# A change to a kernel

A Trainium2 kernel in Tile for eight cores. Each change is traced through the code before it is run; then its result is given, and at the end why.

## The inputs

From the reference program:

~~~python
D_MODEL = 1024
BATCH = 1
SEQ = 1024
DEPTH = 1
GLA_HEADS = 4
GLA_DK = D_MODEL // (2 * GLA_HEADS)
GLA_DV = D_MODEL // GLA_HEADS
GLA_RANK = 16
GLA_TAU = 16.0
GLA_CHUNK = 64
MLSTM_HEADS = 4
MLSTM_INNER = D_MODEL
MLSTM_DH = MLSTM_INNER // MLSTM_HEADS
MLSTM_CONV = 4
MLSTM_BLOCK = 4
MLSTM_NBLK = MLSTM_INNER // MLSTM_BLOCK
MLSTM_CHUNK = 64
FOX_HEADS = 8
FOX_DH = D_MODEL // FOX_HEADS
FOX_QBLOCK = 128
N_BRANCH = 3
D_FF = ((8 * D_MODEL // 3 + 255) // 256) * 256
FFN_CONV = 3
EPS = 1e-6
IN_SPLITS = (
    GLA_HEADS * GLA_DK, GLA_HEADS * GLA_DK, GLA_HEADS * GLA_DV, GLA_RANK, GLA_HEADS * GLA_DV,
    MLSTM_INNER, MLSTM_INNER,
    FOX_HEADS * FOX_DH, FOX_HEADS * FOX_DH, FOX_HEADS * FOX_DH, FOX_HEADS, FOX_HEADS * FOX_DH,
    N_BRANCH * D_MODEL,
)
N_IN = sum(IN_SPLITS)
kernel_name = 'hybrid_gla_mlstm_fox_convffn'
_first_inputs = setup_float32
_narrow_inputs = setup_float32
~~~

The reference program's inputs, by name, type and shape, before any split over the cores:

~~~text
x: bfloat16 [1, 1024, 1024]
norm_mix: bfloat16 [1, 1024]
w_in: bfloat16 [1, 1024, 12312]
b_gate: bfloat16 [1, 3, 1024]
gla_w_lr: bfloat16 [1, 16, 512]
gla_b_lr: bfloat16 [1, 512]
gla_norm: bfloat16 [1, 1024]
mlstm_conv_w: bfloat16 [1, 4, 1024]
mlstm_conv_b: bfloat16 [1, 1024]
mlstm_wq: bfloat16 [1, 256, 4, 4]
mlstm_wk: bfloat16 [1, 256, 4, 4]
mlstm_wv: bfloat16 [1, 256, 4, 4]
mlstm_w_i: bfloat16 [1, 3072, 4]
mlstm_b_i: bfloat16 [1, 4]
mlstm_w_f: bfloat16 [1, 3072, 4]
mlstm_b_f: bfloat16 [1, 4]
mlstm_skip: bfloat16 [1, 1024]
mlstm_norm: bfloat16 [1, 1024]
fox_b_f: bfloat16 [1, 8]
w_branch: bfloat16 [1, 3, 1024, 1024]
w_out: bfloat16 [1, 1024, 1024]
norm_ffn: bfloat16 [1, 1024]
ffn_w_up: bfloat16 [1, 1024, 5632]
ffn_conv_w: bfloat16 [1, 3, 5632]
ffn_conv_b: bfloat16 [1, 5632]
ffn_w_down: bfloat16 [1, 2816, 1024]
norm_final: bfloat16 [1024]
~~~

## The kernel

This version passes the check below. Parts that the changes do not touch are left out, as marked.

~~~python
import numpy as np
import concourse.bass as bass
from concourse import mybir
from concourse.kernels.custom_comms.mesh import (
    tile_mesh_allgather_device,
    tile_mesh_alltoall_device,
)
F32 = mybir.dt.float32
BF = mybir.dt.bfloat16
ACT = mybir.ActivationFunctionType
ALU = mybir.AluOpType
AX = mybir.AxisListType
GROUPS = [list(range(8))]
P = 128
S = 1024
NB = 8
HALF = 512
TT = 130
EPS = 1e-6
C_GQ, C_GK, C_GV, C_GLR, C_GR = 0, 512, 1024, 2048, 2064
C_MX, C_MZ = 3088, 4112
C_FQ, C_FK, C_FV, C_FF, C_FOG, C_GATE = 5136, 6160, 7184, 8208, 8216, 9240
NTM = 273
NFF = 22
GJ = 2
NG = NFF // GJ
def input_shard_spec():
    return {}
def kernel(tc, ins, outs):
    nc = tc.nc
    out = outs[0]
    out2 = out[0] if len(out.shape) == 3 else out
    V, A, G, T, SP = nc.vector, nc.scalar, nc.gpsimd, nc.tensor, nc.sync
    pid = nc.sync.partition_id()
    own = SP.snap(pid * P)
# ... lines 36 to 41 stand in the diff
    zrow[0] = 0.0
    halo_tab = nc.inline_tensor(zrow, name="halo_tab")
    from contextlib import ExitStack
# ... lines 45 to 54 stand in the diff
        return ps.tile(shape, dt, tag="pp", name=name)
    def ptb(shape, dt=F32, name="pb"):
        return psb.tile(shape, dt, tag="pb", name=name)
    identf = const.tile([P, P], F32, name="identf")
    G.memset(identf[:], 1.0)
    G.affine_select(out=identf[:], in_=identf[:], compare_op=ALU.is_equal, fill=0.0, base=0,
                    pattern=[[-1, P]], channel_multiplier=1)
    ident = const.tile([P, P], BF, name="ident")
    G.tensor_copy(ident[:], identf[:])
    onesf = const.tile([P, P], F32, name="onesf")
    G.memset(onesf[:], 1.0)
    ones = const.tile([P, P], BF, name="ones")
    G.memset(ones[:], 1.0)
    trif = const.tile([P, P], F32, name="trif")
    G.affine_select(out=trif[:], in_=onesf[:], compare_op=ALU.is_ge, fill=0.0, base=0,
# ... lines 70 to 73 left out
    G.affine_select(out=tric[:], in_=onesf[:], compare_op=ALU.is_ge, fill=0.0, base=63,
                    pattern=[[0, P]], channel_multiplier=-1)
    G.tensor_sub(tric[:], trif[:], tric[:])
    mbig = const.tile([P, P], BF, name="mbig")
    G.memset(mbig[:], 0.0)
    G.affine_select(out=mbig[:], in_=mbig[:], compare_op=ALU.is_ge, fill=1e30, base=0,
                    pattern=[[-1, P]], channel_multiplier=1)
    mask4 = const.tile([P, 32, 4], BF, name="mask4")
    G.memset(mask4[:], 1.0)
    G.affine_select(out=mask4[:], in_=mask4[:], compare_op=ALU.is_ge, fill=0.0, base=0,
                    pattern=[[-4, 32], [0, 4]], channel_multiplier=1)
    G.affine_select(out=mask4[:], in_=mask4[:], compare_op=ALU.is_ge, fill=0.0, base=3,
                    pattern=[[4, 32], [0, 4]], channel_multiplier=-1)
    zero1 = const.tile([P, 1], F32, name="zero1")
    G.memset(zero1[:], 0.0)
    epsc = const.tile([P, 1], F32, name="epsc")
# ... lines 90 to 96 stand in the diff
        t = w1p.tile([P, 8, P], BF, tag="w1", name="w_" + nm)
        SP.dma_start(out=t[:], in_=w_in[:, :, col])
        wtiles[nm] = t
        return t
    def load_x(i):
        t = xbig[i // 4][:, i % 4, :]
        SP.dma_start(out=t, in_=x2d[i * P:(i + 1) * P, :])
        xt.append(t)
# ... lines 105 to 169 stand in the diff
            for i in range(4):
                T.transpose(tp[:, i * P:(i + 1) * P], xt[4 * hf + i][:, d * P:(d + 1) * P], ident[:])
            dst = hT[:, d, hf * HALF:(hf + 1) * HALF]
            if d % 2 == 0:
                V.tensor_scalar_mul(dst, tp[:], cols[:, NM + d:NM + d + 1])
            else:
                A.activation(dst, tp[:], ACT.Copy, scale=cols[:, NM + d:NM + d + 1])
    def proj(nm, hf):
        p = pt([P, HALF])
        for k in range(8):
            T.matmul(p[:], lhsT=wtiles[nm][:, k, :], rhs=hT[:, k, hf * HALF:(hf + 1) * HALF],
                     start=(k == 0), stop=(k == 7))
# ... lines 182 to 194 stand in the diff
        for ti, nm in enumerate(("mxA", "mxB")):
            p = proj(nm, hf)
            A.activation(mxp[ti][:, 4 + hf * HALF:4 + (hf + 1) * HALF], p[:], ACT.Copy)
    for ti in range(2):
        acc = p1.tile([P, S], BF, tag="cacc", bufs=2, name=f"cacc{ti}")
        cw = CW + 4 * ti
        V.tensor_scalar(acc[:], mxp[ti][:, 4:4 + S], cols[:, cw + 3:cw + 4],
                        cols[:, CB + ti:CB + ti + 1], op0=ALU.mult, op1=ALU.add)
        for j in range(3):
            V.scalar_tensor_tensor(acc[:], mxp[ti][:, 1 + j:1 + j + S], cols[:, cw + j:cw + j + 1],
                                   acc[:], op0=ALU.mult, op1=ALU.add)
        th = p1.tile([P, S], BF, tag="th", bufs=2, name=f"th{ti}")
        A.activation(th[:], acc[:], ACT.Tanh, scale=0.5)
# ... lines 208 to 269 stand in the diff
    for b in range(8):
        p = pt([P, NTM])
        for k in range(8):
            T.matmul(p[:], lhsT=hT[:, k, b * P:(b + 1) * P], rhs=wtm[:, k, :],
                     start=(k == 0), stop=(k == 7))
        A.activation(vtm[:, b, :], p[:, 0:256], ACT.Copy)
        V.tensor_copy(fcol[:, b:b + 1], p[:, 256:257])
        V.tensor_copy(lrt[:, b, :], p[:, 257:273])
    def logsig(dst, src, bias, n, nm):
        z = const.tile([P, n], F32, name=nm + "z")
        a = const.tile([P, n], F32, name=nm + "a")
        if bias is None:
            V.tensor_copy(z[:], src)
        else:
            V.tensor_scalar(z[:], src, bias, None, op0=ALU.add)
        A.activation(a[:], z[:], ACT.Abs)
        A.activation(a[:], a[:], ACT.Exp, scale=-1.0)
        A.activation(a[:], a[:], ACT.Ln, bias=1.0)
        V.scalar_tensor_tensor(dst, z[:], 0.0, a[:], op0=ALU.min, op1=ALU.subtract)
    def prefix(lf, nm):
        inc = const.tile([P, 8], F32, name=nm + "inc")
# ... lines 291 to 308 stand in the diff
    for b in range(8):
        T.transpose(lp[:, b * P:(b + 1) * P], lrt[:, b, :], ident[:])
# ... lines 311 to 317 stand in the diff
        p = pt([P, 4, P])
        for b in range(4):
            bb = 4 * hf + b
            T.matmul(p[:, b, :], lhsT=lrT[:, bb * P:(bb + 1) * P], rhs=wlr[:], start=True, stop=True)
        V.tensor_add(zg[:, 4 * hf:4 * hf + 4, :], p[:], gbb[:].unsqueeze(1).to_broadcast([P, 4, P]))
    za = p1.tile([P, 8, P], F32, tag="f4k", bufs=3, name="za")
    A.activation(za[:], zg[:], ACT.Abs)
    A.activation(za[:], za[:], ACT.Exp, scale=-1.0)
    A.activation(za[:], za[:], ACT.Ln, bias=1.0)
# ... lines 327 to 335 left out
    gbv = gb2[:].rearrange("p (b t) -> p b t", b=8)
    A.activation(E1[:], gb2[:], ACT.Exp, scale=1.0 / 16.0)
    A.activation(E2[:], gb2[:], ACT.Exp, scale=-1.0 / 16.0)
    A.activation(elast[:], gbv[:, :, P - 1], ACT.Exp, scale=1.0 / 16.0)
    mps = pt([P, 8])
    for b in range(8):
# ... lines 342 to 351 stand in the diff
                               op0=ALU.mult, op1=ALU.mult)
        p = proj("gk", hf)
        V.tensor_mul(gki[:, hs(hf)], p[:], E2[:, hs(hf)])
    gkt = p1.tile([P, 8, P], BF, tag="th", bufs=2, name="gkt")
    kp = pt([P, 8, P], BF)
    for b in range(8):
        T.transpose(kp[:, b, :], gki[:, b * P:(b + 1) * P], ident[:])
    V.tensor_copy(gkt[:], kp[:])
    gatt = p1.tile([P, 8, P], BF, tag="th", bufs=2, name="gatt")
    for hf in range(2):
        p = pt([P, 4, P])
        for b in range(4):
            bb = 4 * hf + b
            T.matmul(p[:, b, :], lhsT=gki[:, bb * P:(bb + 1) * P], rhs=gqi[:, bb * P:(bb + 1) * P],
                     start=True, stop=True)
        V.tensor_mul(gatt[:, 4 * hf:4 * hf + 4, :], p[:], tri[:].unsqueeze(1).to_broadcast([P, 4, P]))
    gS = p1.tile([P, 8, P], F32, tag="f4k", bufs=3, name="gS")
    gSb = p1.tile([P, 8, P], BF, tag="pr", bufs=2, name="gSb")
    gU = p1.tile([P, 8, P], F32, tag="f4k", bufs=3, name="gU")
    for hf in range(2):
        p = pt([P, 4, P])
        for b in range(4):
            bb = 4 * hf + b
            T.matmul(p[:, b, :], lhsT=gkt[:, bb, :], rhs=vtm[:, bb, 128:256], start=True, stop=True)
        V.tensor_mul(gU[:, 4 * hf:4 * hf + 4, :], p[:],
                     elast[:, 4 * hf:4 * hf + 4].unsqueeze(2).to_broadcast([P, 4, P]))
    for b in range(1, 8):
        if b == 1:
            V.tensor_copy(gS[:, 1, :], gU[:, 0, :])
        else:
# ... lines 382 to 395 stand in the diff
        G.memset(s[0:np_, 0, 0:2], 0.0)
        G.tensor_copy(s[0:np_, 1:8, 0:2], s[0:np_, 0:7, P:P + 2])
    yg_s, yg_r = sendbuf("yg")
    ssg_s = comm.tile([1, 8, TT], F32, name="ssg_s")
    ssg_r = comm.tile([1, 8, TT], F32, name="ssg_r")
    for hf in range(2):
        p = pt([P, 4, P])
        for b in range(4):
            bb = 4 * hf + b
            T.matmul(p[:, b, :], lhsT=vtm[:, bb, 128:256], rhs=gatt[:, bb, :], start=True, stop=(bb == 0))
            if bb > 0:
                T.matmul(p[:, b, :], lhsT=gSb[:, bb, :], rhs=gqi[:, bb * P:(bb + 1) * P],
                         start=False, stop=True)
        sq = p1.tile([P, HALF], BF, tag="thh", bufs=3, name="sqg")
        pf = p[:].rearrange("p b t -> p (b t)")
        A.activation(sq[:], pf, ACT.Square)
        V.scalar_tensor_tensor(yg_s[:, 4 * hf:4 * hf + 4, 2:TT], p[:], c_half[:, 3:4],
                               grs[:, hs(hf)].rearrange("p (b t) -> p b t", b=4),
                               op0=ALU.mult, op1=ALU.mult)
        sp = pt([1, HALF])
        T.matmul(sp[:], lhsT=ones[:, 0:1], rhs=sq[:], start=True, stop=True)
        V.tensor_copy(ssg_s[:, 4 * hf:4 * hf + 4, 2:TT], sp[:].rearrange("p (b t) -> p b t", b=4))
    halo_fix(yg_s)
# ... lines 419 to 446 stand in the diff
            sps = ptb([P, S])
            for c0 in range(0, W, HALF):
                c1 = min(c0 + HALF, W)
                last = c1 == W
                T.matmul(sps[:, c0:c1], lhsT=fqT[:, tb * P:W], rhs=fkT[:, c0:c1], start=True, stop=not last)
            T.matmul(sps[:, tb * P:W], lhsT=tri_neg(nc, const, ident), rhs=mbig[:], start=False, stop=True)
            sx = p1.tile([P, S], F32, tag="f4k", bufs=3, name="sx")
            nm = p1.tile([P, 2], F32, tag="nm", bufs=3, name="nm")
            V.tensor_tensor_reduce(out=sx[:, 0:W], in0=sps[:, 0:W], in1=Fbc[:, 0:W], scale=1.0, scalar=3e38,
                                   op0=ALU.add, op1=ALU.min, accum_out=nm[:, 0:1])
            pr = p1.tile([P, S], BF, tag="pr", bufs=2, name="pr")
            A.activation(pr[:, 0:W], sx[:, 0:W], ACT.Exp, scale=-1.0, bias=nm[:, 0:1], accum_out=nm[:, 1:2])
            rc = p1.tile([P, 1], F32, tag="rc", bufs=3, name="rc")
            V.reciprocal(rc[:], nm[:, 1:2])
            V.tensor_scalar(pr[:, 0:W], pr[:, 0:W], rc[:], 0.25, op0=ALU.mult, op1=ALU.mult)
            tp = pt([P, 8, P], BF)
# ... lines 463 to 469 left out
        for sb in range(4 * hf + 4):
            lo = max(0, sb - 4 * hf) * P
            T.matmul(o[:, lo:HALF], lhsT=vtm[:, sb, 0:128], rhs=PT[:, sb, lo:HALF],
                     start=(sb == 0), stop=(sb == 4 * hf + 3))
        V.scalar_tensor_tensor(yf_s[:, 4 * hf:4 * hf + 4, 2:TT],
                               fot[:, hs(hf)].rearrange("p (b t) -> p b t", b=4), 1.0,
                               o[:].rearrange("p (b t) -> p b t", b=4), op0=ALU.add, op1=ALU.mult)
    halo_fix(yf_s)
    tile_mesh_alltoall_device(tc, yf_r[:], yf_s[:], replica_groups=GROUPS, stream="y")
    gred = const.tile([P, 8, 2], F32, name="gred")
    V.tensor_reduce(gred[:].rearrange("p b t -> p (b t)"), grecv[:].rearrange("p s g -> p g s"),
                    axis=AX.X, op=ALU.add)
    icol = const.tile([P, 8], F32, name="icol")
    V.tensor_scalar(icol[:], gred[:, :, 0], bcolf[:, 1:2], None, op0=ALU.add)
    mlf = const.tile([P, 8], F32, name="mlf")
    logsig(mlf[:], gred[:, :, 1], bcolf[:, 2:3], 8, "ml")
    mpre = prefix(mlf[:], "ml")
    Fp = pt([P, 8])
    T.matmul(Fp[:], lhsT=trif[:], rhs=mlf[:], start=True, stop=False)
# ... lines 489 to 515 stand in the diff
        acc2 = ptb([P, 2, HALF], name="macc2")
        for sb in range(4 * hf + 4):
            lo = max(0, sb - 4 * hf) * P
            diag = sb >= 4 * hf
            g0 = hf * HALF + lo
            g1 = (hf + 1) * HALF
            sp = pt([P, HALF])
            for ti in range(2):
                T.matmul(sp[:, lo:HALF], lhsT=mk[ti][:, sb * P:(sb + 1) * P], rhs=mq[ti][:, g0:g1],
                         start=(ti == 0), stop=(ti == 1))
            wt = p1.tile([P, HALF], BF, tag="wt", bufs=2, name="wt")
            off = lo
            if diag:
                dg = p1.tile([P, P], F32, tag="dg", bufs=2, name="dg")
                V.tensor_scalar(dg[:], Mbc[:, g0:g0 + P], acol[:, sb:sb + 1], 0.0,
# ... lines 531 to 535 left out
            if off < HALF:
                A.activation(wt[:, off:HALF], Mbc[:, hf * HALF + off:g1], ACT.Exp, scale=-1.0,
                             bias=acol[:, sb:sb + 1])
# ... lines 539 to 544 left out
        s0 = p1.tile([P, HALF], BF, tag="thh", bufs=3, name="s0")
        s1_ = p1.tile([P, HALF], BF, tag="thh", bufs=3, name="s1")
# ... lines 547 to 550 left out
        den = p1.tile([P, HALF], F32, tag="den", bufs=1, name="den")
        A.activation(den[:], acc2[:, 0, :], ACT.Square, scale=EPS ** 0.5)
        V.tensor_max(den[:], den[:], en[:, hs(hf)])
        V.scalar_tensor_tensor(den[:], acc2[:, 1, :], 1.0 / 256.0, den[:], op0=ALU.mult, op1=ALU.add)
        A.activation(den[:], den[:], ACT.Ln)
        A.activation(den[:], den[:], ACT.Exp, scale=-0.5)
        y1 = p1.tile([P, HALF], BF, tag="y1", bufs=1, name="y1")
        V.scalar_tensor_tensor(y1[:], acc[:, 0, :], c_half[:, 4:5], den[:], op0=ALU.mult, op1=ALU.mult)
        V.scalar_tensor_tensor(y1[:], xc2[0][:, hs(hf)], skip8[:], y1[:], op0=ALU.mult, op1=ALU.add)
        V.tensor_mul(ym_s[:, 4 * hf:4 * hf + 4, 2:TT], y1[:].rearrange("p (b t) -> p b t", b=4),
                     mzs[:, hs(hf)].rearrange("p (b t) -> p b t", b=4))
    halo_fix(ym_s)
    tile_mesh_alltoall_device(tc, ym_r[:], ym_s[:], replica_groups=GROUPS, stream="y")
    gts = []
    for n in range(3):
# ... lines 566 to 588 stand in the diff
    SP.dma_start(out=xh[:], in_=x2d[bass.ds(hrow, 2), :])
    crow = t2.tile([88, 2, P], BF, name="crow")
    for j in range(3):
        SP.dma_start(out=crow[44 * (j % 2):44 * (j % 2) + 44, j // 2, :],
                     in_=ins["ffn_conv_w"][0, j].rearrange("(j p) -> j p", p=P))
    SP.dma_start(out=crow[44:88, 1, :], in_=ins["ffn_conv_b"][0].rearrange("(j p) -> j p", p=P))
    ccol = t2.tile([P, 2, 88], F32, name="ccol")
    cp2 = pt2([P, 2, 88], BF)
    for j in range(2):
        T.transpose(cp2[:, j, :], crow[:, j, :], ident[0:88, 0:88])
    V.tensor_copy(ccol[:], cp2[:])
    CWj = [ccol[:, 0, 0:44], ccol[:, 0, 44:88], ccol[:, 1, 0:44], ccol[:, 1, 44:88]]
    gfin = t2.tile([P, S], BF, name="gfin")
    SP.dma_start(out=gfin[:], in_=ins["norm_final"][:].unsqueeze(0).partition_broadcast(P))
    w_up = ins["ffn_w_up"][0].rearrange("(k p) (a c) -> p k a c", p=P, a=2)
    ups = []
    wdn = t2.tile([P, NFF, S], BF, name="wdn")
    w_dn = ins["ffn_w_down"][0].rearrange("(j p) c -> p j c", p=P)
    extra = {}
    for g in range(NG):
# ... lines 609 to 615 stand in the diff
        for a in range(2):
            SP.dma_start(out=t[:, :, a, :], in_=w_up[:, :, a, g * GJ * P:(g + 1) * GJ * P])
        ups.append(t)
        SP.dma_start(out=wdn[:, g * GJ:(g + 1) * GJ, :], in_=w_dn[:, g * GJ:(g + 1) * GJ, :])
    xoT = t2.tile([P, 8, TT], BF, name="xoT")
    for hf in range(2):
        p = pt2([P, 4, TT], BF)
        for i in range(4):
            m = 4 * hf + i
            T.transpose(p[:, i, 0:2], xh[:, m * P:(m + 1) * P], ident[0:2, 0:2])
            T.transpose(p[:, i, 2:TT], xo[:, m * P:(m + 1) * P], ident[:])
        V.tensor_copy(xoT[:, 4 * hf:4 * hf + 4, :], p[:])
    rg = t2.tile([P, 4, TT], F32, name="rg")
    for a in range(2):
        p = pt2([P, 2, TT])
        for i in range(2):
            h = 2 * a + i
            for e in range(2):
                T.matmul(p[:, i, :], lhsT=onesf[0:1, :], rhs=ssg_r[:, 2 * h + e, :], start=(e == 0), stop=(e == 1))
        A.activation(rg[:, 2 * a:2 * a + 2, :], p[:], ACT.Ln, scale=1.0 / 256.0, bias=epsc[:])
    A.activation(rg[:], rg[:], ACT.Exp, scale=-0.5)
# ... lines 637 to 642 stand in the diff
        n_m = min(3, 8 - m0)
        prods = []
        for n in (0, 2, 1):
            p = pt2([P, 3, TT])
            for i in range(n_m):
                m = m0 + i
                for k in range(8):
                    T.matmul(p[:, i, :], lhsT=wb[n][:, k, m * P:(m + 1) * P], rhs=ys[n][:, k, :],
                             start=(k == 0), stop=(k == 7))
            q = t2.tile([P, 3, TT], BF, tag=f"q{n}", bufs=2, name="q")
            V.scalar_tensor_tensor(q[:, 0:n_m, :], gts[n][:, m0:m0 + n_m, :], 1.0, p[:, 0:n_m, :],
                                   op0=ALU.add, op1=ALU.mult)
            prods.append(q)
        V.tensor_add(prods[0][:, 0:n_m, :], prods[0][:, 0:n_m, :], prods[1][:, 0:n_m, :])
        V.tensor_add(mg[:, m0:m0 + n_m, :], prods[0][:, 0:n_m, :], prods[2][:, 0:n_m, :])
    x2T = t2.tile([P, 8, TT], BF, name="x2T")
    sqx = t2.tile([P, 8, TT], BF, name="sqx")
    ssp = psd.tile([P, TT], F32, name="ssp")
    for m0 in range(0, 8, 3):
        n_m = min(3, 8 - m0)
        p = pt2([P, 3, TT])
        for i in range(n_m):
            m = m0 + i
            for k in range(8):
                T.matmul(p[:, i, :], lhsT=wo[:, k, m * P:(m + 1) * P], rhs=mg[:, k, :],
                         start=(k == 0), stop=(k == 7))
        V.tensor_add(x2T[:, m0:m0 + n_m, :], p[:, 0:n_m, :], xoT[:, m0:m0 + n_m, :])
        A.activation(sqx[:, m0:m0 + n_m, :], x2T[:, m0:m0 + n_m, :], ACT.Square)
        for i in range(n_m):
            m = m0 + i
            T.matmul(ssp[:], lhsT=ones[:], rhs=sqx[:, m, :], start=(m == 0), stop=(m == 7))
    r2 = t2.tile([P, TT], F32, name="r2")
    A.activation(r2[:], ssp[:], ACT.Ln, scale=1.0 / S, bias=epsc[:])
    A.activation(r2[:], r2[:], ACT.Exp, scale=-0.5)
# ... lines 677 to 683 stand in the diff
        T.matmul(dacc[:, m // 4, (m % 4) * P:(m % 4 + 1) * P], lhsT=x2T[:, m, 2:TT], rhs=ident[:],
                 start=(m % 4 == 0), stop=False)
    for g in range(NG):
        ua = t2.tile([P, GJ, 2, P], BF, tag="ua", bufs=3, name="ua")
        for i in range(GJ):
            j = g * GJ + i
            p = pt2([P, 2, TT])
            for a in range(2):
                for k in range(8):
                    T.matmul(p[:, a, :], lhsT=ups[g][:, k, a, i * P:(i + 1) * P], rhs=h2[:, k, :],
                             start=(k == 0), stop=(k == 7))
            for a in range(2):
                c = a * NFF + j
                cc = t2.tile([P, P], BF, tag="cc", bufs=6, name="cc")
                A.activation(cc[:], p[:, a, 2:TT], ACT.Identity, scale=CWj[2][:, c:c + 1], bias=CWj[3][:, c:c + 1])
                V.scalar_tensor_tensor(cc[:], p[:, a, 1:TT - 1], CWj[1][:, c:c + 1], cc[:], op0=ALU.mult, op1=ALU.add)
                V.scalar_tensor_tensor(ua[:, i, a, :], p[:, a, 0:P], CWj[0][:, c:c + 1], cc[:], op0=ALU.mult, op1=ALU.add)
        sg = t2.tile([P, GJ, P], BF, tag="sg", bufs=2, name="sg")
        A.activation(sg[:], ua[:, :, 1, :], ACT.Silu)
        uu = t2.tile([P, GJ, P], BF, tag="uu", bufs=3, name="uu")
        V.tensor_mul(uu[:], sg[:], ua[:, :, 0, :])
        for i in range(GJ):
            j = g * GJ + i
            for hf in range(2):
                T.matmul(dacc[:, hf, :], lhsT=uu[:, i, :], rhs=wdn[:, j, hs(hf)], start=False, stop=(j == NFF - 1))
    ssf = t2.tile([P, 2], F32, name="ssf")
    jk = t2.tile([P, HALF], BF, name="jk")
    for hf in range(2):
        A.activation(jk[:], dacc[:, hf, :], ACT.Square, accum_out=ssf[:, hf:hf + 1])
    rf = t2.tile([P, 1], F32, name="rf")
    V.tensor_add(rf[:], ssf[:, 0:1], ssf[:, 1:2])
    A.activation(rf[:], rf[:], ACT.Ln, scale=1.0 / S, bias=epsc[:])
    A.activation(rf[:], rf[:], ACT.Exp, scale=-0.5)
# ... lines 717 to 723 stand in the diff
        eng.dma_start(out=out2[r * P:(r + 1) * P, :], in_=allo[:, r, :])
    es.close()
def tri_neg(nc, const, ident):
    return ident[:]
~~~

## The check

Each version is built for the chip and then run in the instruction-level simulator with its race detector on. The run must end, and the outputs must be finite and agree with the reference within bounds. A version can fail by a data race, a semaphore race, a deadlock, NaN or inf, wrong values, a read of memory that it has not written, or a refusal by the build. The simulator fills memory that was never written with NaN and refuses most reads of bytes that still belong to an earlier tile. Tile gives a tile its slot at its first write; tiles of one tag take their slots in the order in which the code first writes them, while other ready work may be reordered; a deadlock over slots is found when the kernel is built.

## Change 1, to the kernel above

~~~diff
--- before.py
+++ after.py
@@ -36,6 +36,10 @@
     head = SP.snap(pid // 2)
     oth = SP.snap((pid // 2 * 2 + (1 - pid % 2)) * P)
     hrow = SP.snap((pid * P + (S - 2)) % S)
+    gpid = G.partition_id()
+    gown = G.snap(gpid * P)
+    ghead = G.snap(gpid // 2)
+    goth = G.snap((gpid // 2 * 2 + (1 - gpid % 2)) * P)
     w_in = ins["w_in"][0].rearrange("(k p) c -> p k c", p=P)
     x2d = ins["x"][0]
     zrow = np.ones((8, 1), np.float32)
@@ -45,10 +49,11 @@
     es = ExitStack()
     const = es.enter_context(tc.tile_pool(name="const", bufs=1))
     wbr = es.enter_context(tc.tile_pool(name="wbr", bufs=1))
+    A.preload_act_table_set("natural_log_exp_and_others")
     comm = es.enter_context(tc.tile_pool(name="comm", bufs=1))
     s1 = ExitStack()
     p1 = s1.enter_context(tc.tile_pool(name="p1", bufs=1))
-    w1p = s1.enter_context(tc.tile_pool(name="w1p", bufs=6))
+    w1p = s1.enter_context(tc.tile_pool(name="w1p", bufs=3))
     ps = s1.enter_context(tc.psum_pool(name="ps", bufs=4))
     psb = s1.enter_context(tc.psum_pool(name="psb", bufs=2))
     def pt(shape, dt=F32, name="pp"):
@@ -90,7 +95,7 @@
     G.memset(epsc[:], EPS)
     lneps = const.tile([P, 1], F32, name="lneps")
     G.memset(lneps[:], float(np.log(EPS)))
-    xbig = [p1.tile([P, 4, S], BF, tag="PT", bufs=2, name=f"xbig{i}") for i in range(2)]
+    xbig = [p1.tile([P, 4, S], BF, tag=("PT", "mqk")[i], name=f"xbig{i}") for i in range(2)]
     xt = []
     wtiles = {}
     def load_w(nm, col):
@@ -105,65 +110,84 @@
     for i in range(4):
         load_x(i)
     load_w("mxA", bass.ds(own + C_MX, P))
-    rows = const.tile([40, P], BF, name="rows")
-    NM, NF_, BG, GN, GB, CW, CB, SK, MN = 0, 8, 16, 19, 20, 21, 29, 31, 32
-    SP.dma_start(out=rows[NM:NM + 8, :], in_=ins["norm_mix"][0].rearrange("(k p) -> k p", p=P))
-    SP.dma_start(out=rows[CW:CW + 4, :], in_=ins["mlstm_conv_w"][0, :, bass.ds(own, P)])
-    SP.dma_start(out=rows[CW + 4:CW + 8, :], in_=ins["mlstm_conv_w"][0, :, bass.ds(oth, P)])
-    SP.dma_start(out=rows[CB:CB + 1, :], in_=ins["mlstm_conv_b"][:, bass.ds(own, P)])
-    SP.dma_start(out=rows[CB + 1:CB + 2, :], in_=ins["mlstm_conv_b"][:, bass.ds(oth, P)])
-    SP.dma_start(out=rows[NF_:NF_ + 8, :], in_=ins["norm_ffn"][0].rearrange("(k p) -> k p", p=P))
-    SP.dma_start(out=rows[BG:BG + 3, :], in_=ins["b_gate"][0, :, bass.ds(own, P)])
-    SP.dma_start(out=rows[GN:GN + 1, :], in_=ins["gla_norm"][:, bass.ds(own, P)])
-    SP.dma_start(out=rows[GB:GB + 1, :], in_=ins["gla_b_lr"][:, bass.ds(head * P, P)])
-    SP.dma_start(out=rows[SK:SK + 1, :], in_=ins["mlstm_skip"][:, bass.ds(own, P)])
-    SP.dma_start(out=rows[MN:MN + 1, :], in_=ins["mlstm_norm"][:, bass.ds(own, P)])
-    NROW = 33
-    load_w("mxB", bass.ds(oth + C_MX, P))
-    wq4 = const.tile([P, 5, 4], BF, name="wq4")
-    for j, (nm, o) in enumerate((("mlstm_wq", own), ("mlstm_wk", own), ("mlstm_wv", own),
-                                 ("mlstm_wq", oth), ("mlstm_wk", oth))):
-        SP.dma_start(out=wq4[:, j, :],
-                     in_=ins[nm][0].rearrange("n c d -> (n c) d")[bass.ds(o, P), :])
-    wv4b = const.tile([P, 4], BF, name="wv4b")
-    SP.dma_start(out=wv4b[:], in_=ins["mlstm_wv"][0].rearrange("n c d -> (n c) d")[bass.ds(oth, P), :])
-    wif = const.tile([P, 3, 8], BF, name="wif")
-    for j in range(3):
-        SP.dma_start(out=wif[:, j, 0:4], in_=ins["mlstm_w_i"][0, bass.ds(own + j * S, P), :])
-        SP.dma_start(out=wif[:, j, 4:8], in_=ins["mlstm_w_f"][0, bass.ds(own + j * S, P), :])
     for i in range(4, 8):
         load_x(i)
-    wtm = p1.tile([P, 8, NTM], BF, name="wtm")
+    load_w("mxB", bass.ds(oth + C_MX, P))
+    load_w("gr", bass.ds(own + C_GR, P))
+    load_w("mz", bass.ds(own + C_MZ, P))
+    load_w("fog", bass.ds(own + C_FOG, P))
+    wtm = p1.tile([P, 8, NTM], BF, tag="wtm", name="wtm")
     SP.dma_start(out=wtm[:, :, 0:128], in_=w_in[:, :, bass.ds(own + C_FV, P)])
     SP.dma_start(out=wtm[:, :, 128:256], in_=w_in[:, :, bass.ds(own + C_GV, P)])
     SP.dma_start(out=wtm[:, :, 256:257], in_=w_in[:, :, bass.ds(pid + C_FF, 1)])
     SP.dma_start(out=wtm[:, :, 257:273], in_=w_in[:, :, C_GLR:C_GLR + 16])
+    load_w("fq", bass.ds(own + C_FQ, P))
+    load_w("fk", bass.ds(own + C_FK, P))
+    load_w("gq", bass.ds(head * P, P))
+    load_w("gk", bass.ds(head * P + C_GK, P))
+    wb = []
+    for n in range(3):
+        load_w(f"gt{n}", bass.ds(own + (C_GATE + n * S), P))
+    for n in range(3):
+        t = wbr.tile([P, 8, S], BF, tag=f"wb{n}", name=f"wb{n}")
+        SP.dma_start(out=t[:], in_=ins["w_branch"][0, n].rearrange("(k p) c -> p k c", p=P))
+        wb.append(t)
+    wo = wbr.tile([P, 8, S], BF, tag="wo", name="wo")
+    SP.dma_start(out=wo[:], in_=ins["w_out"][0].rearrange("(k p) c -> p k c", p=P))
+    rowsA = const.tile([18, P], BF, name="rowsA")
+    rowsB = const.tile([15, P], BF, name="rowsB")
+    NM, CW, CB = 0, 8, 16
+    NF_, BG, GN, GB, SK, MN = 0, 8, 11, 12, 13, 14
+    G.dma_start(out=rowsA[NM:NM + 8, :], in_=ins["norm_mix"][0].rearrange("(k p) -> k p", p=P))
+    G.dma_start(out=rowsA[CW:CW + 4, :], in_=ins["mlstm_conv_w"][0, :, bass.ds(gown, P)])
+    G.dma_start(out=rowsA[CW + 4:CW + 8, :], in_=ins["mlstm_conv_w"][0, :, bass.ds(goth, P)])
+    G.dma_start(out=rowsA[CB:CB + 1, :], in_=ins["mlstm_conv_b"][:, bass.ds(gown, P)])
+    G.dma_start(out=rowsA[CB + 1:CB + 2, :], in_=ins["mlstm_conv_b"][:, bass.ds(goth, P)])
+    wq4 = const.tile([P, 5, 4], BF, name="wq4")
+    for j, (nm, o) in enumerate((("mlstm_wq", gown), ("mlstm_wk", gown), ("mlstm_wv", gown),
+                                 ("mlstm_wq", goth), ("mlstm_wk", goth))):
+        G.dma_start(out=wq4[:, j, :],
+                    in_=ins[nm][0].rearrange("n c d -> (n c) d")[bass.ds(o, P), :])
+    wv4b = const.tile([P, 4], BF, name="wv4b")
+    G.dma_start(out=wv4b[:], in_=ins["mlstm_wv"][0].rearrange("n c d -> (n c) d")[bass.ds(goth, P), :])
+    wif = const.tile([P, 3, 8], BF, name="wif")
+    for j in range(3):
+        G.dma_start(out=wif[:, j, 0:4], in_=ins["mlstm_w_i"][0, bass.ds(gown + j * S, P), :])
+        G.dma_start(out=wif[:, j, 4:8], in_=ins["mlstm_w_f"][0, bass.ds(gown + j * S, P), :])
     bcols = const.tile([P, 3], BF, name="bcols")
-    SP.dma_start(out=bcols[:, 0:1], in_=ins["fox_b_f"][:, bass.ds(pid, 1)].partition_broadcast(P))
-    SP.dma_start(out=bcols[:, 1:2], in_=ins["mlstm_b_i"][:, bass.ds(head, 1)].partition_broadcast(P))
-    SP.dma_start(out=bcols[:, 2:3], in_=ins["mlstm_b_f"][:, bass.ds(head, 1)].partition_broadcast(P))
+    G.dma_start(out=bcols[:, 0:1], in_=ins["fox_b_f"][:, bass.ds(gpid, 1)].partition_broadcast(P))
+    wlr = const.tile([16, P], BF, name="wlr")
+    G.dma_start(out=wlr[:], in_=ins["gla_w_lr"][0, :, bass.ds(ghead * P, P)])
+    G.dma_start(out=rowsB[GB:GB + 1, :], in_=ins["gla_b_lr"][:, bass.ds(ghead * P, P)])
+    G.dma_start(out=rowsB[GN:GN + 1, :], in_=ins["gla_norm"][:, bass.ds(gown, P)])
+    G.dma_start(out=rowsB[SK:SK + 1, :], in_=ins["mlstm_skip"][:, bass.ds(gown, P)])
+    G.dma_start(out=rowsB[MN:MN + 1, :], in_=ins["mlstm_norm"][:, bass.ds(gown, P)])
+    G.dma_start(out=rowsB[NF_:NF_ + 8, :], in_=ins["norm_ffn"][0].rearrange("(k p) -> k p", p=P))
+    G.dma_start(out=rowsB[BG:BG + 3, :], in_=ins["b_gate"][0, :, bass.ds(gown, P)])
+    G.dma_start(out=bcols[:, 1:2], in_=ins["mlstm_b_i"][:, bass.ds(ghead, 1)].partition_broadcast(P))
+    G.dma_start(out=bcols[:, 2:3], in_=ins["mlstm_b_f"][:, bass.ds(ghead, 1)].partition_broadcast(P))
     halo = const.tile([P, 1], F32, name="halo")
-    SP.dma_start(out=halo[:], in_=halo_tab[bass.ds(pid, 1), :].partition_broadcast(P))
-    wlr = const.tile([16, P], BF, name="wlr")
-    SP.dma_start(out=wlr[:], in_=ins["gla_w_lr"][0, :, bass.ds(head * P, P)])
-    cols = const.tile([P, NROW], F32, name="cols")
-    cps = pt([P, NROW], BF)
-    T.transpose(cps[:], rows[0:NROW, :], ident[0:NROW, 0:NROW])
+    G.dma_start(out=halo[:], in_=halo_tab[bass.ds(gpid, 1), :].partition_broadcast(P))
+    cols = const.tile([P, 18], F32, name="cols")
+    cps = pt([P, 18], BF)
+    T.transpose(cps[:], rowsA[:], ident[0:18, 0:18])
     V.tensor_copy(cols[:], cps[:])
-    c_half = const.tile([P, 5], F32, name="c_half")
-    V.tensor_scalar_mul(c_half[:, 0:3], cols[:, BG:BG + 3], 0.5)
-    V.tensor_scalar_mul(c_half[:, 3:4], cols[:, GN:GN + 1], 0.25)
-    V.tensor_scalar_mul(c_half[:, 4:5], cols[:, MN:MN + 1], 0.25)
-    skip8 = const.tile([P, 1], F32, name="skip8")
-    V.tensor_scalar_mul(skip8[:], cols[:, SK:SK + 1], 0.125)
+    colsB = const.tile([P, 15], F32, name="colsB")
     hT = p1.tile([P, 8, S], BF, name="hT")
     ssx = const.tile([P, 8], F32, name="ssx")
-    junk = p1.tile([P, S], BF, tag="pr", bufs=2, name="junk")
     for hf in range(2):
         for i in range(4 * hf, 4 * hf + 4):
-            A.activation(junk[:], xt[i], ACT.Square, accum_out=ssx[:, i:i + 1])
-            A.activation(ssx[:, i:i + 1], ssx[:, i:i + 1], ACT.Ln, scale=1.0 / S, bias=epsc[:])
-            A.activation(ssx[:, i:i + 1], ssx[:, i:i + 1], ACT.Exp, scale=-0.5)
+            if i % 2 == 0:
+                jk1 = p1.tile([P, S], BF, tag="pr", bufs=2, name="jk1")
+                A.activation(jk1[:], xt[i], ACT.Square, accum_out=ssx[:, i:i + 1])
+            else:
+                jk2 = p1.tile([P, S], BF, tag="th", bufs=2, name="jk2")
+                V.tensor_tensor_reduce(out=jk2[:], in0=xt[i], in1=xt[i], scale=1.0, scalar=0.0,
+                                       op0=ALU.mult, op1=ALU.add, accum_out=ssx[:, i:i + 1])
+        h4 = slice(4 * hf, 4 * hf + 4)
+        A.activation(ssx[:, h4], ssx[:, h4], ACT.Ln, scale=1.0 / S, bias=epsc[:])
+        A.activation(ssx[:, h4], ssx[:, h4], ACT.Exp, scale=-0.5)
+        for i in range(4 * hf, 4 * hf + 4):
             V.tensor_scalar_mul(xt[i], xt[i], ssx[:, i:i + 1])
         for d in range(8):
             tp = pt([P, HALF], BF)
@@ -182,13 +206,9 @@
         return p
     def hs(hf):
         return slice(hf * HALF, (hf + 1) * HALF)
-    load_w("gq", bass.ds(head * P, P))
-    load_w("gk", bass.ds(head * P + C_GK, P))
-    load_w("fq", bass.ds(own + C_FQ, P))
-    load_w("fk", bass.ds(own + C_FK, P))
     mxp, xc2 = [], []
     for ti, nm in enumerate(("mxA", "mxB")):
-        t = p1.tile([P, S + 4], BF, name=f"mxp{ti}")
+        t = p1.tile([P, S + 4], BF, tag="mxp", bufs=2, name=f"mxp{ti}")
         G.memset(t[:, 0:4], 0.0)
         mxp.append(t)
     for hf in range(2):
@@ -208,62 +228,22 @@
         xc = p1.tile([P, S], BF, name=f"xc{ti}")
         V.scalar_tensor_tensor(xc[:], th[:], 1.0, acc[:], op0=ALU.add, op1=ALU.mult)
         xc2.append(xc)
-    bd = []
-    for j in range(6):
-        t = const.tile([P, 32, 4], BF, name=f"bd{j}")
-        src = wq4[:, j, :] if j < 5 else wv4b[:, :]
-        V.scalar_tensor_tensor(t[:], mask4[:], 0.5 if j not in (2, 5) else 1.0,
-                               src.unsqueeze(1).to_broadcast([P, 32, 4]),
-                               op0=ALU.mult, op1=ALU.mult)
-        bd.append(t[:].rearrange("p a b -> p (a b)"))
-    bdT = const.tile([P, 3, P], BF, name="bdT")
-    bp = pt([P, 3, P], BF)
-    for j in range(3):
-        T.transpose(bp[:, j, :], bd[j], ident[:])
-    V.tensor_copy(bdT[:], bp[:])
-    wef = const.tile([P, 16], BF, name="wef")
-    wp = pt([P, 16])
-    T.matmul(wp[:, 0:8], lhsT=bdT[:, 0, :], rhs=wif[:, 0, :], start=True, stop=False)
-    T.matmul(wp[:, 0:8], lhsT=bdT[:, 1, :], rhs=wif[:, 1, :], start=False, stop=True)
-    T.matmul(wp[:, 8:16], lhsT=bdT[:, 2, :], rhs=wif[:, 2, :], start=True, stop=True)
-    V.tensor_copy(wef[:], wp[:])
-    gp = pt([P, 64])
-    for b in range(8):
-        T.matmul(gp[:, b * 8:b * 8 + 8], lhsT=xc2[0][:, b * P:(b + 1) * P], rhs=wef[:, 0:8],
-                 start=True, stop=False)
-        T.matmul(gp[:, b * 8:b * 8 + 8], lhsT=mxp[0][:, 4 + b * P:4 + (b + 1) * P], rhs=wef[:, 8:16],
-                 start=False, stop=True)
-    gsend = comm.tile([P, 8, 16], F32, name="gsend")
-    grecv = comm.tile([P, 8, 16], F32, name="grecv")
-    gv = gsend[:].rearrange("p (h e) (b t) -> p h e b t", e=2, t=2)
-    gpv = gp[:].rearrange("p (b t h) -> p b t h", b=8, t=2)
-    for h in range(4):
-        V.tensor_copy(gv[:, h, 0], gpv[:, :, :, h])
-        V.tensor_copy(gv[:, h, 1], gpv[:, :, :, h])
-    tile_mesh_alltoall_device(tc, grecv[:], gsend[:], replica_groups=GROUPS, stream="g")
-    mq, mk = [], []
-    for ti in range(2):
-        for lst, j, sc, nm in ((mq, 0, 1.0 / 16.0, "mq"), (mk, 1, 1.0, "mk")):
-            t = p1.tile([P, S], BF, name=f"{nm}{ti}")
-            for hf in range(2):
-                p = pt([P, HALF])
-                T.matmul(p[:], lhsT=bd[j + 3 * ti], rhs=xc2[ti][:, hs(hf)], start=True, stop=True)
-                if hf == 0:
-                    A.activation(t[:, hs(hf)], p[:], ACT.Copy, scale=sc)
-                else:
-                    V.tensor_scalar_mul(t[:, hs(hf)], p[:], sc)
-            lst.append(t)
-    mv = []
-    for ti, j in ((0, 2), (1, 5)):
-        t = p1.tile([P, 8, P], BF, name=f"mv{ti}")
-        for hf in range(2):
-            p = pt([P, HALF])
-            for b in range(4):
-                bb = 4 * hf + b
-                T.matmul(p[:, b * P:(b + 1) * P], lhsT=mxp[ti][:, 4 + bb * P:4 + (bb + 1) * P],
-                         rhs=bd[j], start=True, stop=True)
-            A.activation(t[:, 4 * hf:4 * hf + 4, :].rearrange("p b c -> p (b c)"), p[:], ACT.Copy)
-        mv.append(t)
+    grs = p1.tile([P, S], BF, name="grs")
+    for hf in range(2):
+        p = proj("gr", hf)
+        th = p1.tile([P, HALF], BF, tag="thh", bufs=3, name="thr")
+        A.activation(th[:], p[:], ACT.Tanh, scale=0.5)
+        V.scalar_tensor_tensor(grs[:, hs(hf)], th[:], 1.0, p[:], op0=ALU.add, op1=ALU.mult)
+    mzs = p1.tile([P, S], BF, name="mzs")
+    for hf in range(2):
+        p = proj("mz", hf)
+        th = p1.tile([P, HALF], BF, tag="thh", bufs=3, name="thz")
+        A.activation(th[:], p[:], ACT.Tanh, scale=0.5)
+        V.scalar_tensor_tensor(mzs[:, hs(hf)], th[:], 1.0, p[:], op0=ALU.add, op1=ALU.mult)
+    fot = p1.tile([P, S], BF, name="fot")
+    for hf in range(2):
+        p = proj("fog", hf)
+        A.activation(fot[:, hs(hf)], p[:], ACT.Tanh, scale=0.5)
     vtm = p1.tile([P, 8, 256], BF, name="vtm")
     fcol = const.tile([P, 8], F32, name="fcol")
     lrt = const.tile([P, 8, 16], BF, name="lrt")
@@ -291,18 +271,86 @@
         V.tensor_tensor_scan(inc[:], onesf[:, 0:8], lf, 0.0, op0=ALU.mult, op1=ALU.add)
         V.tensor_sub(inc[:], inc[:], lf)
         return inc
+    cpb = pt([P, 15], BF)
+    T.transpose(cpb[:], rowsB[:], ident[0:15, 0:15])
+    V.tensor_copy(colsB[:], cpb[:])
+    c_half = const.tile([P, 5], F32, name="c_half")
+    V.tensor_scalar_mul(c_half[:, 3:4], colsB[:, GN:GN + 1], 0.25)
+    V.tensor_scalar_mul(c_half[:, 4:5], colsB[:, MN:MN + 1], 0.25)
+    skip8 = const.tile([P, 1], F32, name="skip8")
+    V.tensor_scalar_mul(skip8[:], colsB[:, SK:SK + 1], 0.125)
+    bd = []
+    for j in range(6):
+        t = const.tile([P, 32, 4], BF, name=f"bd{j}")
+        src = wq4[:, j, :] if j < 5 else wv4b[:, :]
+        V.scalar_tensor_tensor(t[:], mask4[:], 0.5 if j not in (2, 5) else 1.0,
+                               src.unsqueeze(1).to_broadcast([P, 32, 4]),
+                               op0=ALU.mult, op1=ALU.mult)
+        bd.append(t[:].rearrange("p a b -> p (a b)"))
+    bdT = const.tile([P, 3, P], BF, name="bdT")
+    bp = pt([P, 3, P], BF)
+    for j in range(3):
+        T.transpose(bp[:, j, :], bd[j], ident[:])
+    V.tensor_copy(bdT[:], bp[:])
+    wef = const.tile([P, 16], BF, name="wef")
+    wp = pt([P, 16])
+    T.matmul(wp[:, 0:8], lhsT=bdT[:, 0, :], rhs=wif[:, 0, :], start=True, stop=False)
+    T.matmul(wp[:, 0:8], lhsT=bdT[:, 1, :], rhs=wif[:, 1, :], start=False, stop=True)
+    T.matmul(wp[:, 8:16], lhsT=bdT[:, 2, :], rhs=wif[:, 2, :], start=True, stop=True)
+    V.tensor_copy(wef[:], wp[:])
+    gp = pt([P, 64])
+    for b in range(8):
+        T.matmul(gp[:, b * 8:b * 8 + 8], lhsT=xc2[0][:, b * P:(b + 1) * P], rhs=wef[:, 0:8],
+                 start=True, stop=False)
+        T.matmul(gp[:, b * 8:b * 8 + 8], lhsT=mxp[0][:, 4 + b * P:4 + (b + 1) * P], rhs=wef[:, 8:16],
+                 start=False, stop=True)
+    gsend = comm.tile([P, 8, 16], F32, name="gsend")
+    grecv = comm.tile([P, 8, 16], F32, name="grecv")
+    gv = gsend[:].rearrange("p (h e) (b t) -> p h e b t", e=2, t=2)
+    gpv = gp[:].rearrange("p (b t h) -> p b t h", b=8, t=2)
+    for h in range(4):
+        V.tensor_copy(gv[:, h, 0], gpv[:, :, :, h])
+        V.tensor_copy(gv[:, h, 1], gpv[:, :, :, h])
+    tile_mesh_alltoall_device(tc, grecv[:], gsend[:], replica_groups=GROUPS, stream="g")
+    mqk = p1.tile([P, 4, S], BF, tag="mqk", name="mqk")
+    mq, mk = [], []
+    for ti in range(2):
+        for lst, j, sc, nm in ((mq, 0, 1.0 / 16.0, "mq"), (mk, 1, 1.0, "mk")):
+            t = mqk[:, 2 * ti + j, :]
+            for hf in range(2):
+                p = pt([P, HALF])
+                T.matmul(p[:], lhsT=bd[j + 3 * ti], rhs=xc2[ti][:, hs(hf)], start=True, stop=True)
+                if hf == 0:
+                    A.activation(t[:, hs(hf)], p[:], ACT.Copy, scale=sc)
+                else:
+                    V.tensor_scalar_mul(t[:, hs(hf)], p[:], sc)
+            lst.append(t)
+    mv = []
+    for ti, j in ((0, 2), (1, 5)):
+        t = p1.tile([P, 8, P], BF, name=f"mv{ti}")
+        for hf in range(2):
+            p = pt([P, HALF])
+            for b in range(4):
+                bb = 4 * hf + b
+                T.matmul(p[:, b * P:(b + 1) * P], lhsT=mxp[ti][:, 4 + bb * P:4 + (bb + 1) * P],
+                         rhs=bd[j], start=True, stop=True)
+            A.activation(t[:, 4 * hf:4 * hf + 4, :].rearrange("p b c -> p (b c)"), p[:], ACT.Copy)
+        mv.append(t)
     bcolf = const.tile([P, 3], F32, name="bcolf")
     V.tensor_copy(bcolf[:], bcols[:])
     flf = const.tile([P, 8], F32, name="flf")
     logsig(flf[:], fcol[:], bcolf[:, 0:1], 8, "fx")
     fpre = prefix(flf[:], "fx")
     Fbc = p1.tile([P, S], F32, name="Fbc")
+    Fcp = pt([P, 8])
+    T.matmul(Fcp[:], lhsT=trif[:], rhs=flf[:], start=True, stop=False)
+    T.matmul(Fcp[:], lhsT=onesf[:], rhs=fpre[:], start=False, stop=True)
+    Fcs = const.tile([P, 8], F32, name="Fcs")
+    V.tensor_copy(Fcs[:], Fcp[:])
     fb = ptb([P, S])
     for b in range(8):
-        T.matmul(fb[:, b * P:(b + 1) * P], lhsT=flf[:, b:b + 1].to_broadcast([P, P]), rhs=trif[:],
-                 start=True, stop=False)
-        T.matmul(fb[:, b * P:(b + 1) * P], lhsT=fpre[:, b:b + 1].to_broadcast([P, P]), rhs=onesf[:],
-                 start=False, stop=True)
+        T.matmul(fb[:, b * P:(b + 1) * P], lhsT=Fcs[:, b:b + 1].to_broadcast([P, P]), rhs=identf[:],
+                 start=True, stop=True)
     V.tensor_copy(Fbc[:], fb[:])
     lrT = p1.tile([16, S], BF, tag="th", bufs=2, name="lrT")
     lp = pt([16, S], BF)
@@ -311,7 +359,7 @@
     V.tensor_copy(lrT[:], lp[:])
     gbb = const.tile([P, P], F32, name="gbb")
     gbp = pt([P, P])
-    T.matmul(gbp[:], lhsT=cols[:, GB:GB + 1].to_broadcast([P, P]), rhs=identf[:], start=True, stop=True)
+    T.matmul(gbp[:], lhsT=colsB[:, GB:GB + 1].to_broadcast([P, P]), rhs=identf[:], start=True, stop=True)
     V.tensor_copy(gbb[:], gbp[:])
     zg = p1.tile([P, 8, P], F32, tag="f4k", bufs=3, name="zg")
     for hf in range(2):
@@ -342,10 +390,15 @@
         T.matmul(mps[:, b:b + 1], lhsT=zg[:, b, :], rhs=trif[:, 63:64], start=True, stop=True)
     A.activation(emid[:], mps[:], ACT.Exp, scale=1.0 / 16.0)
     V.tensor_mul(decay[:], elast[:], emid[:])
+    fqT = p1.tile([P, S + 4], BF, tag="mxp", bufs=2, name="fqT")
+    fkT = p1.tile([P, S + 4], BF, tag="mxp", bufs=2, name="fkT")
+    for hf in range(2):
+        p = proj("fq", hf)
+        A.activation(fqT[:, hs(hf)], p[:], ACT.Copy, scale=-(float(P) ** -0.5))
+        p = proj("fk", hf)
+        V.tensor_copy(fkT[:, hs(hf)], p[:])
     gqi = p1.tile([P, S], BF, name="gqi")
     gki = p1.tile([P, S], BF, name="gki")
-    load_w("gr", bass.ds(own + C_GR, P))
-    load_w("mz", bass.ds(own + C_MZ, P))
     for hf in range(2):
         p = proj("gq", hf)
         V.scalar_tensor_tensor(gqi[:, hs(hf)], p[:], float(P) ** -0.5, E1[:, hs(hf)],
@@ -382,14 +435,8 @@
             V.scalar_tensor_tensor(gS[:, b, :], gS[:, b - 1, :], decay[:, b - 1:b], gU[:, b - 1, :],
                                    op0=ALU.mult, op1=ALU.add)
         V.tensor_scalar_mul(gSb[:, b, :], gS[:, b, :], emid[:, b:b + 1])
-    grs = p1.tile([P, S], BF, name="grs")
-    for hf in range(2):
-        p = proj("gr", hf)
-        th = p1.tile([P, HALF], BF, tag="thh", bufs=3, name="thr")
-        A.activation(th[:], p[:], ACT.Tanh, scale=0.5)
-        V.scalar_tensor_tensor(grs[:, hs(hf)], th[:], 1.0, p[:], op0=ALU.add, op1=ALU.mult)
     def sendbuf(nm, n=TT, dt=BF):
-        s = p1.tile([P, 8, n], dt, name=nm + "_s")
+        s = p1.tile([P, 8, n], dt, tag="snd", bufs=3, name=nm + "_s")
         r = comm.tile([P, 8, n], dt, name=nm + "_r")
         return s, r
     def halo_fix(s, np_=P):
@@ -419,28 +466,9 @@
     halo_fix(ssg_s, 1)
     tile_mesh_alltoall_device(tc, yg_r[:], yg_s[:], replica_groups=GROUPS, stream="y")
     tile_mesh_alltoall_device(tc, ssg_r[:], ssg_s[:], replica_groups=GROUPS, stream="y")
-    fqT = p1.tile([P, S], BF, name="fqT")
-    fkT = p1.tile([P, S], BF, name="fkT")
-    load_w("fog", bass.ds(own + C_FOG, P))
-    for n in range(3):
-        load_w(f"gt{n}", bass.ds(own + (C_GATE + n * S), P))
-    wb = []
-    for n in (0, 2):
-        t = wbr.tile([P, 8, S], BF, tag=f"wb{n}", name=f"wb{n}")
-        SP.dma_start(out=t[:], in_=ins["w_branch"][0, n].rearrange("(k p) c -> p k c", p=P))
-        wb.append(t)
-    for hf in range(2):
-        p = proj("fq", hf)
-        A.activation(fqT[:, hs(hf)], p[:], ACT.Copy, scale=-(float(P) ** -0.5))
-        p = proj("fk", hf)
-        V.tensor_copy(fkT[:, hs(hf)], p[:])
-    fot = p1.tile([P, S], BF, name="fot")
-    for hf in range(2):
-        p = proj("fog", hf)
-        A.activation(fot[:, hs(hf)], p[:], ACT.Tanh, scale=0.5)
     yf_s, yf_r = sendbuf("yf")
     for hf in range(2):
-        PT = p1.tile([P, 8, HALF], BF, tag="PT", bufs=2, name="PT")
+        PT = p1.tile([P, 8, HALF], BF, tag="PT", name="PT")
         for i in range(4):
             tb = 4 * hf + i
             W = (tb + 1) * P
@@ -489,27 +517,21 @@
     T.matmul(Fp[:], lhsT=onesf[:], rhs=mpre[:], start=False, stop=True)
     acol = const.tile([P, 8], F32, name="acol")
     V.tensor_sub(acol[:], icol[:], Fp[:])
+    Fms = const.tile([P, 8], F32, name="Fms")
+    V.tensor_copy(Fms[:], Fp[:])
     ab = ptb([P, S])
     for b in range(8):
         T.matmul(ab[:, b * P:(b + 1) * P], lhsT=acol[:, b:b + 1].to_broadcast([P, P]), rhs=identf[:],
                  start=True, stop=True)
-    Mbc = p1.tile([P, S], F32, name="Mbc")
+    Mbc = p1.tile([P, S], F32, tag="wtm", name="Mbc")
     V.tensor_tensor_scan(Mbc[:], zero1[:].to_broadcast([P, S]), ab[:], 0.0, op0=ALU.add, op1=ALU.max)
     fb2 = ptb([P, S])
     for b in range(8):
-        T.matmul(fb2[:, b * P:(b + 1) * P], lhsT=mlf[:, b:b + 1].to_broadcast([P, P]), rhs=trif[:],
-                 start=True, stop=False)
-        T.matmul(fb2[:, b * P:(b + 1) * P], lhsT=mpre[:, b:b + 1].to_broadcast([P, P]), rhs=onesf[:],
-                 start=False, stop=True)
+        T.matmul(fb2[:, b * P:(b + 1) * P], lhsT=Fms[:, b:b + 1].to_broadcast([P, P]), rhs=identf[:],
+                 start=True, stop=True)
     en = p1.tile([P, S], F32, tag="f4k", bufs=3, name="en")
     V.tensor_add(en[:], Mbc[:], fb2[:])
     A.activation(en[:], en[:], ACT.Exp, scale=-2.0, bias=lneps[:])
-    mzs = p1.tile([P, S], BF, name="mzs")
-    for hf in range(2):
-        p = proj("mz", hf)
-        th = p1.tile([P, HALF], BF, tag="thh", bufs=3, name="thz")
-        A.activation(th[:], p[:], ACT.Tanh, scale=0.5)
-        V.scalar_tensor_tensor(mzs[:, hs(hf)], th[:], 1.0, p[:], op0=ALU.add, op1=ALU.mult)
     ym_s, ym_r = sendbuf("ym")
     for hf in range(2):
         acc = ptb([P, 2, HALF], name="macc")
@@ -566,23 +588,18 @@
         s, r = sendbuf(f"gt{n}")
         for hf in range(2):
             p = proj(f"gt{n}", hf)
-            A.activation(s[:, 4 * hf:4 * hf + 4, 2:TT], p[:].rearrange("p (b t) -> p b t", b=4), ACT.Tanh,
-                         scale=0.5, bias=c_half[:, n:n + 1])
+            A.activation(s[:, 4 * hf:4 * hf + 4, 2:TT], p[:].rearrange("p (b t) -> p b t", b=4), ACT.Identity,
+                         bias=colsB[:, BG + n:BG + n + 1])
         halo_fix(s)
         tile_mesh_alltoall_device(tc, r[:], s[:], replica_groups=GROUPS, stream="t")
         gts.append(r)
     s1.close()
     t2 = es.enter_context(tc.tile_pool(name="t2", bufs=1, reuse_waits="tile"))
-    wup = es.enter_context(tc.tile_pool(name="wup", bufs=4, reuse_waits="tile"))
+    wup = es.enter_context(tc.tile_pool(name="wup", bufs=5, reuse_waits="tile"))
     ps2 = es.enter_context(tc.psum_pool(name="ps2", bufs=5))
     psd = es.enter_context(tc.psum_pool(name="psd", bufs=1))
     def pt2(shape, dt=F32, name="p2"):
         return ps2.tile(shape, dt, tag="p2", name=name)
-    t = t2.tile([P, 8, S], BF, tag="wb1", name="wb1")
-    SP.dma_start(out=t[:], in_=ins["w_branch"][0, 1].rearrange("(k p) c -> p k c", p=P))
-    wb.insert(1, t)
-    wo = t2.tile([P, 8, S], BF, tag="wo", name="wo")
-    SP.dma_start(out=wo[:], in_=ins["w_out"][0].rearrange("(k p) c -> p k c", p=P))
     xo = t2.tile([P, S], BF, name="xo")
     SP.dma_start(out=xo[:], in_=x2d[bass.ds(own, P), :])
     xh = t2.tile([2, S], BF, name="xh")
@@ -609,7 +626,7 @@
         if 4 <= g < 10:
             n = (0, 2, 1)[(g - 4) // 2]
             if g % 2 == 0:
-                extra[n] = (t2 if n == 1 else wbr).tile([P, 2, 8, 2, GJ * P], BF, tag=f"wb{n}", name=f"upx{n}")
+                extra[n] = wbr.tile([P, 2, 8, 2, GJ * P], BF, tag=f"wb{n}", name=f"upx{n}")
             t = extra[n][:, g % 2]
         else:
             t = wup.tile([P, 8, 2, GJ * P], BF, tag="up", name=f"up{g}")
@@ -637,6 +654,8 @@
     ygn = t2.tile([P, 8, TT], BF, name="ygn")
     V.tensor_mul(ygn[:].rearrange("p (h e) t -> p h e t", e=2), yg_r[:].rearrange("p (h e) t -> p h e t", e=2),
                  rg[:].unsqueeze(2).to_broadcast([P, 4, 2, TT]))
+    for n in range(3):
+        A.activation(gts[n][:], gts[n][:], ACT.Tanh, scale=0.5)
     ys = [ygn, ym_r, yf_r]
     mg = t2.tile([P, 8, TT], BF, name="mg")
     for m0 in range(0, 8, 3):
@@ -677,7 +696,7 @@
     V.tensor_scalar_mul(r2[:, 0:2], r2[:, 0:2], halo[:])
     h2 = t2.tile([P, 8, TT], BF, name="h2")
     for m in range(8):
-        V.scalar_tensor_tensor(h2[:, m, :], x2T[:, m, :], cols[:, NF_ + m:NF_ + m + 1], r2[:],
+        V.scalar_tensor_tensor(h2[:, m, :], x2T[:, m, :], colsB[:, NF_ + m:NF_ + m + 1], r2[:],
                                op0=ALU.mult, op1=ALU.mult)
     dacc = psd.tile([P, 2, HALF], F32, name="dacc")
     for m in range(8):
@@ -717,7 +736,7 @@
     yo = t2.tile([P, S], BF, name="yo")
     for hf in range(2):
         V.scalar_tensor_tensor(yo[:, hs(hf)], dacc[:, hf, :], rf[:], gfin[:, hs(hf)], op0=ALU.mult, op1=ALU.mult)
-    allo = t2.tile([P, 8, S], BF, tag="wo", name="allo")
+    allo = wbr.tile([P, 8, S], BF, tag="wo", name="allo")
     tile_mesh_allgather_device(tc, allo[:], yo[:], "R p f -> S p R f", replica_groups=GROUPS, stream="y")
     for r in range(8):
         eng = SP if r % 2 == 0 else A
~~~

### Trace

1. Hunks in order.
 - 36: four values `gpid`, `gown`, `ghead`, `goth` snapped on the GpSimd queue.
 - 45: a table preload on ScalarE; `w1p` goes from 6 bufs to 3.
 - 90: `xbig` takes tags `PT` and `mqk`, one slot each.
 - 105: weight loads reordered on SP; small loads moved to GpSimd; `rows` split into `rowsA`/`rowsB`; `wb0..2` and `wo` all in `wbr`; squares split between ScalarE and VectorE.
 - 182, 208, 291, 342, 382: projections moved; `mxp` becomes a two-slot tag shared with `fqT`/`fkT`; `mqk` is one tile; `Fcs` is new.
 - 419, 489: old blocks removed; `Fms` new; `Mbc` takes tag `wtm`; send tiles share `snd`, 3 slots.
 - 566: gates sent raw; `wup` goes from 4 bufs to 5; `wb1`/`wo` leave `t2`.
 - 609, 637, 677, 717: `upx` and `allo` come from `wbr`; Tanh after the exchange; `colsB` for `NF_`.

2. Rows. `rowsA` gets 0..7 (`NM`), 8..11 and 12..15 (`CW`), 16 and 17 (`CB`): all 18 partitions. `rowsB` gets 0..7, 8..10, 11, 12, 13, 14: all 15. Both transposes read written bytes only. Printed reads of `cols` use `NM`, `CW`, `CB`; `GB`, `GN`, `MN`, `SK`, `BG`, `NF_` read `colsB`, copied from `cpb` before each of them. `c_half[:, 0:3]` is no longer written, and its one printed reader now uses `colsB[:, BG + n:BG + n + 1]`.

3. Do three `w1` slots lock up? The load order is mxA, mxB, gr, mz, fog, fq, fk, gq, gk, gt0, gt1, gt2. Slots: mxA 0, mxB 1, gr 2, mz 0 after mxA, fog 1 after mxB, fq 2 after gr, fk 0 after mz, gq 1 after fog, gk 2 after fq, gt0 0 after fk, gt1 1 after gq, gt2 2 after gk. Uses come in the same order. `proj("mxA", 0)` needs `hT`, which needs the x loads ahead of it on SP and `rowsA` from the GpSimd queue. `wtm` is loaded behind fog, which needs mxB finished; mxB does not need `wtm`. No cycle follows from the printed order.

4. Shared tags. `fqT` and `fkT` take the slots of `mxp0` and `mxp1`; the last readers, the `mv` matmuls, stand earlier in the code, and those need only `bd` and PSUM. Columns 1024..1027 of `fqT` are unwritten, but its reads end at `W` = 1024. `mqk` follows `xbig[1]`, whose last reads are the `hT` transposes. `PT` with one slot: the second half waits for the `o` matmuls of the first, which need nothing from the second. `Mbc` (4096 bytes) follows `wtm` (4368) after the `vtm` matmuls. `snd`: `ym` is third, `gt0` waits for the exchange of `yg`, already issued. These close.

5. Values. For `Fbc`, `lhsT` is `Fcs[:, b]` broadcast over 128 columns and `rhs` is `identf`, so out[m, n] = sum over k of F[k]·I[k, n] = F[n]. That is the former prefix row. `Fms` is the same. The gate is now sent as z + b, and Tanh with scale 0.5 is applied in `gts[n]`; the former bias was 0.5·b, so 0.5·(z + b) agrees. Core 0's halo zeros give tanh(0) = 0, as before. The VectorE square has two bf16 SBUF inputs starting at partition 0, so the Trainium skill's quadrant hazard ("VectorE: DVE Perf Modes") does not apply.

6. Space in the second stage. Is there room for a fifth `up` tile? Moving `wb1` and `wo` from `t2` to `wbr` is neutral there: 32768 bytes leave one pool and enter the other, and `upx1` and `allo` only follow their tags. One `up` tile is 8·2·256·2 = 8192 bytes, so the stage grows by 8192, above the const changes of a few hundred.

7. The sum in bytes per partition after `s1.close()`, when `const`, `wbr`, `comm`, `t2` and `wup` are live.
 - `wbr`: 4 · 16384 = 65536.
 - `wup`: 5 · 8192 = 40960.
 - `comm`: six receive tiles of 8·130·2 = 2080 give 12480; `ssg_s` and `ssg_r` 4160 each, 8320, because one-partition tiles reserve every partition; `gsend`, `grecv` 1024. Total 21824.
 - - `t2`, before padding: `wdn` 22·1024·2 = 45056; `xo`, `xh`, `gfin`, `yo` 8192; `crow` 512; `ccol` 704; `xoT`, `rg`, `ygn`, `mg`, `x2T`, `sqx`, `h2` 7·2080 = 14560; three `q` tags of two 780-byte tiles 4680; `r2` 520; `ua` 3072; `cc` 1536; `sg` 1024; `uu` 1536; `jk` 1024. Total 82416.
 - Without `const`: 65536 + 40960 + 21824 + 82416 = 210736.

8. The Trainium skill ("SBUF — State Buffer") gives 224 KiB active less 16 KiB of descriptor scratch, about 208 KiB = 212992. That leaves about 2 KiB for `const`. Printed `const` tiles alone: `identf`, `onesf`, `trif`, `gbb` 4·512 = 2048; `ident`, `ones`, `mbig`, `mask4`, `rowsA`, `rowsB`, `wlr`, `lrt` 8·256 = 2048; six `bd` 1536; `bdT` 768. That is 6400, and `tric` and the small columns add about 1.5 KiB. The stage needs at least 217136, over by more than 4 KiB; with the small tiles nearer 6 KiB.

9. Does the same sum admit the earlier version? With four `up` slots it is 8192 lower, roughly 210.5 thousand bytes, inside about 208 KiB by some 2 KiB. So the limit and sum are consistent with the passing kernel, and a fifth slot of 8192 exceeds what was left. Freed `p1` and `w1p` space is already reused here: `t2` and `wup` open after `s1.close()`.

10. First stage, briefly. Growth is +32768 in `wbr` against savings of 6144 (`w1p`), 8192 (`PT`/`mq`/`mk`), about 4096 (`fqT`/`fkT`), 4096 (`Mbc`) and 6240 (`snd`): about 4 KiB more. The printed tiles give about 210 thousand bytes without `E1` and `E2`, whose allocation is in left-out lines, so that total cannot be settled.

11. Weighing. Slot order, indices and values close in steps 2 to 5. The second-stage total exceeds the SBUF budget on every schedule, and allocation is settled at build, before any run. The forecast is a refusal for lack of space, at the pools opened after `s1.close()` if the first stage fits. The remaining doubt is whether the builder's usable limit is larger than 208 KiB.

Verdict before the run: the build refuses it (chance of passing: 30 in 100).

### Result

The version was refused by the build.

~~~text
ValueError: Not enough space for pool "wup" with 40 kb per partition, max_allocated=0 in MemoryType.SB. There was 33.65625 kb per partition left
Pool allocated at kernel.py:654
~~~

## Trying a fix

Steps 6 to 8 found this. The 40 kb of `wup` are its five 8192-byte `up` slots; 33.65625 kb, or 34464 bytes, remained, 6496 too few. Hunk 566's `bufs=5` set it off. Restoring four slots needs 32768 bytes and leaves the weight prefetch in `wbr` intact.

~~~diff
--- before.py
+++ after.py
@@ -596,5 +596,5 @@
     s1.close()
     t2 = es.enter_context(tc.tile_pool(name="t2", bufs=1, reuse_waits="tile"))
-    wup = es.enter_context(tc.tile_pool(name="wup", bufs=5, reuse_waits="tile"))
+    wup = es.enter_context(tc.tile_pool(name="wup", bufs=4, reuse_waits="tile"))
     ps2 = es.enter_context(tc.psum_pool(name="ps2", bufs=5))
     psd = es.enter_context(tc.psum_pool(name="psd", bufs=1))
~~~

Four slots take 32 kb of the 33.65625 kb left, so the pool fits with 1696 bytes spare. The four-slot rotation is the one that passed before, and the projections ahead of it do not wait for second-stage loads. The refusal may have hidden a fault in the first stage, such as the three `w1` slots or the shared `mxp` and `snd` tags, but their printed orders close. A pass is likely. Chance of passing: 84 in 100.

The patched version passed the check.

The run confirms that four slots fit in what `t2` and the outer pools leave, and that the rest of change 1 builds and passes; the patched version was not run on a chip. It cures the fault and adds no order that the earlier kernel lacked. It gives up the fifth slot: group 10 shares a slot with an earlier group again and waits for its last use. The larger `wbr` prefetch stays.

## Why change 1 failed

A pool must fit in what the pools still open leave, as the message shows; the Trainium skill's SBUF page supplies the usable size of about 208 KiB. Before the change, `bufs=4` kept this sum inside it. Moving `wb1` and `wo` from `t2` to `wbr` cancels out here, because `wbr` stays open and `t2` opens before `wup`, so the fifth slot decides.

On a chip. The build refuses this version, so no program exists and nothing reaches a chip.

The trace in hindsight. The forecast was right. Steps 6 to 8 decided it, and their conclusion holds. Step 1 has three slips: `gpid` is read with `G.partition_id()` and not snapped, the `snd` tag stands in the hunk at 382, and the hunk at 311 is left out. Step 7 leaves `ssf` and `rf`, 8 and 4 bytes, out of `t2`; apart from them and the padding of slots to 32 bytes the 210736 recounts. With `const` the trace put the excess above 4 KiB, nearer 6 KiB, which agrees with the shortfall recounted from the message. A limit of about 208 KiB would imply about 8,600 bytes for `const`, these two small tiles and the padding, near the estimate, so the doubt over a larger limit in step 11 is likely closed, though the message prints no limit. Step 10 left the first stage open over the unseen `E1` and `E2`; the patched version leaves that stage as it was and passes, so it fits. The share of `const` in step 8 rested partly on left-out lines (`tric`, small columns).

To carry over. When a change makes a pool larger, by more `bufs` or by tiles moved into it, add up in bytes every pool still open at that point, one-partition tiles at their full row size, and compare the remainder with the whole pool; do the same for each pool opened while the larger one is still open.
